# A change to a kernel

A Trainium2 kernel in raw Bass. Each change is traced through the code before it is run; then its result is given, and at the end why.

## The inputs

From the reference program:

~~~python
D_MODEL = 1024
BATCH = 1
SEQ = 1024
DEPTH = 1
NORM_EPS = 1e-6
GLA_HEADS = 4
GLA_DV = D_MODEL // GLA_HEADS
GLA_DK = GLA_DV // 2
GLA_QK = GLA_HEADS * GLA_DK
GLA_GATE_RANK = 16
GLA_GATE_NORM = 16.0
GLA_CHUNK = 16
MLSTM_HEADS = 4
MLSTM_DV = D_MODEL // MLSTM_HEADS
MLSTM_DK = MLSTM_DV // 2
MLSTM_QK = MLSTM_HEADS * MLSTM_DK
MLSTM_CHUNK = 64
MLSTM_GATE_CAP = 15.0
MLSTM_M_INIT = -1e30
GDN_HEADS = 8
GDN_DK = D_MODEL // GDN_HEADS
GDN_DV = D_MODEL // GDN_HEADS
GDN_QKV = GDN_HEADS * (2 * GDN_DK + GDN_DV)
GDN_CONV = 4
GDN_CHUNK = 64
N_BRANCHES = 3
D_FF = ((8 * D_MODEL + 3 * 256 - 1) // (3 * 256)) * 256
IN_SIZES = (GLA_QK, GLA_QK, D_MODEL, D_MODEL, GLA_GATE_RANK,
            MLSTM_QK, MLSTM_QK, D_MODEL, D_MODEL, MLSTM_HEADS, MLSTM_HEADS,
            GDN_QKV, D_MODEL, GDN_HEADS, GDN_HEADS,
            N_BRANCHES * D_MODEL)
D_IN = sum(IN_SIZES)
kernel_name = 'hybrid_gla_mlstm_gdn_adaln_block'
_drawn_inputs = setup_inputs
def setup_inputs(seed: int = 0) -> dict:
    key = jax.random.key(seed)
    ks = jax.random.split(key, 24)
    f32 = jnp.float32
    L = DEPTH
    def nrm(k, shape, scale):
        return jax.random.normal(k, shape, f32) * scale
    dt = jnp.exp(jax.random.uniform(ks[15], (L, GDN_HEADS), f32, math.log(1e-3), math.log(0.1)))
    return {
        'x': nrm(ks[0], (BATCH, SEQ, D_MODEL), 1.0),
        'c': nrm(ks[1], (BATCH, D_MODEL), 1.0),
        'ada_w': nrm(ks[2], (L, D_MODEL, 6 * D_MODEL), 0.5 * D_MODEL ** -0.5),
        'ada_b': nrm(ks[3], (L, 6 * D_MODEL), 0.02),
        'norm_mix': 1.0 + nrm(ks[4], (L, D_MODEL), 0.05),
        'norm_ffn': 1.0 + nrm(ks[5], (L, D_MODEL), 0.05),
        'w_in': nrm(ks[6], (L, D_MODEL, D_IN), D_MODEL ** -0.5),
        'gla_w_g2': nrm(ks[7], (L, GLA_GATE_RANK, GLA_QK), GLA_GATE_RANK ** -0.5),
        'gla_b_g2': nrm(ks[8], (L, GLA_QK), 0.1),
        'gla_norm': 1.0 + nrm(ks[9], (L, GLA_DV), 0.05),
        'ml_i_bias': nrm(ks[10], (L, MLSTM_HEADS), 0.1),
        'ml_f_bias': jnp.linspace(3.0, 6.0, MLSTM_HEADS, dtype=f32) + nrm(ks[11], (L, MLSTM_HEADS), 0.1),
        'ml_norm': 1.0 + nrm(ks[12], (L, MLSTM_DV), 0.05),
        'gdn_conv': nrm(ks[13], (L, GDN_CONV, GDN_QKV), GDN_CONV ** -0.5),
        'gdn_a_log': jnp.log(jax.random.uniform(ks[14], (L, GDN_HEADS), f32, 1.0, 16.0)),
        'gdn_dt_bias': dt + jnp.log(-jnp.expm1(-dt)),
        'gdn_norm': 1.0 + nrm(ks[16], (L, GDN_DV), 0.05),
        'w_out': nrm(ks[17], (L, D_MODEL, D_MODEL), D_MODEL ** -0.5),
        'w_ffn_up': nrm(ks[18], (L, D_MODEL, 2 * D_FF), D_MODEL ** -0.5),
        'w_ffn_down': nrm(ks[19], (L, D_FF, D_MODEL), D_FF ** -0.5),
        'norm_final': 1.0 + nrm(ks[20], (D_MODEL,), 0.05),
    }
def setup_inputs(seed=0):
    import zlib
    import numpy as np
    out = dict(_drawn_inputs(seed))
    spreads = {}
    factors = {'norm_mix': 3.428,
     'norm_ffn': 3.828,
     'gla_w_g2': 3.17,
     'gla_b_g2': 8.0,
     'gla_norm': 8.0,
     'ml_i_bias': 64.0,
     'ml_norm': 47.427,
     'gdn_norm': 8.0}
    for name, (base, spread) in spreads.items():
        noise = np.random.default_rng([zlib.crc32(name.encode()), seed]).standard_normal(out[name].shape)
        drawn = base * np.exp(spread * noise) if base else spread * noise
        out[name] = jnp.asarray(drawn.astype(out[name].dtype))
    for name, factor in factors.items():
        out[name] = (out[name] * factor).astype(out[name].dtype)
    return out
~~~

## The kernel

This version passes the check below. Parts that the changes do not touch are left out, as marked.

~~~python
import math
from contextlib import ExitStack
import concourse.bass as bass
from concourse import mybir
F32 = mybir.dt.float32
F32R = mybir.dt.float32r
ALU = mybir.AluOpType
ACT = mybir.ActivationFunctionType
ds = bass.ds
P = 128
D = 1024
S = 1024
EPS = 1e-6
KT = D // P
NT = S // P
GLA_H, GLA_DK, GLA_DV, GLA_RANK, GLA_GATE_NORM, SUB = 4, 128, 256, 16, 16.0, 16
ML_H, ML_DK, ML_DV, ML_CAP, ML_M_INIT = 4, 128, 256, 15.0, -1e30
GDN_H, GDN_DK, GDN_DV, GDN_TAPS = 8, 128, 128, 4
# ... lines 19 to 32 left out
    def __init__(self, sem, step=1):
        self.sem, self.step, self.n = sem, step, 0
# ... lines 35 to 48 left out
def _build(ctx, nc, x, c, ada_w, ada_b, norm_mix, norm_ffn, w_in, gla_w_g2, gla_b_g2, gla_norm,
# ... lines 50 to 58 left out
    def sem(name):
        if name in cleared:
            sems[name] = cleared.pop(name)
        elif name not in sems:
            spare = len(sems) + len(cleared) < MAX_SEMS
            sems[name] = ctx.enter_context(nc.semaphore(name)) if spare else cleared.pop(next(iter(cleared)))
        return sems[name]
# ... lines 66 to 112 left out
    def token_major(bank, t, buf, n0, n1, steps, n_out=0):
# ... lines 114 to 118 left out
    def feature_major(bank, half, buf, n0, steps, n=P):
# ... lines 120 to 144 left out
    gdn_m = part_of(feat_region, 3072, NT, GDN_DV)
# ... lines 146 to 158 left out
    wts = pair_buf[:, 0 * P:4 * P].rearrange("p (c n) -> p c n", c=2)
    at = pair_buf[:, 4 * P:8 * P].rearrange("p (c n) -> p c n", c=2)
    qdec = pair_buf[:, 12 * P:14 * P].rearrange("p (c n) -> p c n", c=2)
# ... lines 162 to 166 left out
    vnew = pair_buf[:, 19 * P:20 * P]
    state_d = mb("state_d", [P, P])
    junk = mb("junk", [P, 256])
    ybuf = mb("ybuf", [P, 2, 256])
    rs = mb("rs", [P, 4])
# ... lines 172 to 195 left out
    gb, rate, c_sig, ss_x, rstd_x, vec_col = (junk[:, o:o + n] for o, n in ((0, 24), (24, 8), (32, 8), (40, 8), (48, 8),
# ... lines 197 to 223 left out
    M = banks[2:8]
# ... lines 225 to 330 left out
        slot, bank = m % ADA_SLOTS, banks[6 + m % 2]
# ... lines 332 to 339 left out
        bank = banks[ADA_COL_BANKS[m]]
# ... lines 341 to 357 left out
        bank = banks[ADA_COL_BANKS[m]]
# ... lines 359 to 423 left out
    def prologue_act(act, step):
        A = nc.scalar.activation
        def x_norm(t):
            act.wait_ge(sem(f"rows_in{t}"), 16)
            step(A(sq_out, x_rows[:, t], ACT.Square, accum_out=ss_x[:, t:t + 1]))
# ... lines 429 to 433 left out
        step(A(c_sig, c_col, ACT.Exp, scale=-1.0), "c_exp")
# ... lines 435 to 458 left out
    def prologue_dve(dve, step):
# ... lines 460 to 470 left out
        step(dve.memset(ybuf[:], 0.0))
# ... lines 472 to 536 left out
        A = nc.scalar.activation
# ... lines 538 to 560 left out
    def lead_dve(dve, step, b):
        tt = dve.tensor_tensor
        if b == 12:
# ... lines 564 to 566 left out
            step(tt(capped, pg[:, :, 16:24], over_tiles(gb[:, 0:8]), ALU.add), "lead_dve")
            step(tt(raw_g[:, :, 0:8], pg[:, :, 24:32], over_tiles(gb[:, 8:16]), ALU.add))
# ... lines 569 to 574 left out
        elif b == 18:
            dve.wait_ge(sem("lead_act"), LEAD_ACT["soft"])
            step(tt(max_g, max_g, exp_g, ALU.add))
# ... lines 578 to 594 left out
        elif b == 32:
# ... lines 596 to 599 left out
            step(tt(ml_g[:, 1], capped[:, :, 0:ML_H], cum_m, ALU.subtract))
            step(dve.tensor_copy(ml_g[:, 2, 1:NT], m_end[:, 0:NT - 1]))
            step(tt(mx[:, 0], tot_m, m_end, ALU.subtract))
            step(dve.tensor_scalar(mx[:, 2], m_col, -1.0, None, ALU.mult))
            step(dve.tensor_scalar(ml_g[:, 0], ml_g[:, 0], LN_DK, None, ALU.add))
            step(tt(mx[:, 1], mx[:, 0], ml_g[:, 2], ALU.add))
            step(tt(mx[:, 0], mx[:, 0], ml_g[:, 1], ALU.add), "lead_dve")
        elif b == 36:
            step(dve.memset(pm, 0.0))
            dve.wait_ge(sem("lead_pe"), LEAD_PE["m"])
            step(dve.memset(vg[:, :, GLA_DV:GLA_DV + 1], 1.0))
    MOD_W = 512
    mod_ring = kt_sub[:, 0].rearrange("p (s a) n -> p s (a n)", s=2)
    mod_acc = kt_sub[:, 1, 2:6].rearrange("p a n -> p (a n)")
    mod_row = mod_ring[0:1, 0]
    MOD_AT = [6 + 4 * k for k in range(KT)]
    MOD_SUM_AT = (43, 46)
    def mod_part(i):
        part, half = 2 + i // 2, i % 2
        return part, half, part % 3 == 2
    def mod_loads(slot, i):
        return KT // 2 * i + (sum(mod_part(n)[2] for n in range(i)) if slot == 0 else 0)
    def mod_sp(sp, i, r):
        part, half, as_row = mod_part(i)
        o = part * D + half * MOD_W
        for k in range(KT):
            if r == (MOD_AT[k - 2] + 1 if k >= 2 else k):
                if k >= 2:
                    sp.wait_ge(sem("mod_acc"), KT * i + k - 1)
                elif i == 0:
                    sp.wait_ge(sem("conv_silu"), 2)
                else:
                    sp.wait_ge(sem("g_sc"), NT * i)
# ... lines 633 to 638 left out
        if as_row and r == MOD_SUM_AT[1] + 4:
# ... lines 640 to 644 left out
    def mod_pe(pe, i, r):
        part, half, as_row = mod_part(i)
        if r == MOD_SUM_AT[0]:
# ... lines 648 to 655 left out
        elif as_row and r == MOD_SUM_AT[1]:
# ... lines 657 to 659 left out
    def mod_dve(dve, step, i, r):
# ... lines 661 to 670 left out
                                              ALU.add), "mod_acc")
        for n in range(2 if as_row else 1):
            if r == MOD_SUM_AT[n] + 2:
                dve.wait_ge(sem("mod_sum"), i + mod_stores(i) + n + 1)
                if as_row:
                    piece = mod_row[:, n * 256:(n + 1) * 256]
                    dve.wait_ge(sem("mod_in0"), 16 * mod_loads(0, i + 1))
                    step(dve.tensor_tensor(piece, piece, M[5][0:1, 256:512], ALU.add), "mod_row")
                else:
                    dst = mod_col[:, 3 if part == 3 else 2, 4 * half:4 * half + 4]
                    step(dve.tensor_tensor(dst, dst, M[5][:, 256:260], ALU.add))
                    if part == 4:
                        step(dve.tensor_tensor(dst, dst, gain_ffn[:, 4 * half:4 * half + 4], ALU.mult))
# ... lines 684 to 690 stand in the diff
        return LB + i * (B1 + B2)
    def p2(i):
        return p1(i) + B1
    def branch(i):
        return "gla" if i < GLA_H else "ml"
    groups, units, spans = [], [], []
    def add_group(halves, width, kind, n, i, r=0):
        groups.append((halves, width))
        units.extend((len(groups) - 1, kind, m, i, r) for m in range(n))
    def add_gdn(i):
        first = len(units)
        qk, v, zg = gdn_cols(i + 1)
        add_group(qk, P, "gqk", 4, i)
        add_group(v, 64, "gv", 2, i)
        add_group(zg, P, "zg", NT, i)
        spans.append((p2(i), [1] * B2, first, len(units)) if i >= 0 else (0, [1] * LB, 0, len(units)))
    units.extend((None, "small", half, -1, 0) for half in range(2))
    add_gdn(-1)
    for i in range(N_IT):
# ... lines 710 to 713 left out
        spans.append((p1(i), [1] * B1, first, len(units)))
        if i < N_IT - 1:
# ... lines 716 to 720 left out
    units.extend((OUT0 + j, "out", t, N_IT - 1, j) for j in range(2) for t in range(NT))
    AHEAD = 3
    units.extend((OUT0 + 2, "out", t, N_IT - 1, 2) for t in range(AHEAD))
    for t in range(NT):
        if t >= AHEAD:
            units.append((OUT0 + 2, "out", t, N_IT - 1, 2))
        units.append((OUT0 + 3, "out", t, N_IT - 1, 3))
        units.append((None, "o2", t, N_IT - 1, 0))
    spans.append((p2(N_IT - 1), [1] * TAIL, first, len(units)))
# ... lines 730 to 758 left out
    QK = {i: min(u for u in range(N_UNITS) if units[u][1] == "qk" and units[u][3] == i) for i in range(N_IT)}
    GDN = {i: min(u for u in range(N_UNITS) if units[u][1] == "gqk" and units[u][3] == i) for i in range(-1, N_IT - 1)}
# ... lines 761 to 789 left out
    def out_unit(pe, u, s0, s1):
        g, kind, t, _, j = units[u]
        cols = slice(t * P, t * P + P)
        for s in range(s0, s1):
# ... lines 794 to 798 left out
            if s == 0:
                pe.wait_ge(sem("gt_lo"), 2 * t + 2)
# ... lines 801 to 820 left out
        A = nc.scalar.activation
# ... lines 822 to 856 left out
    def dve_unit(dve, step, u, stage):
# ... lines 858 to 860 left out
        if kind == "zg":
            factor, raw, gain = gdn_m[:, n], mg[:, n, 0:P], gain_d[:]
# ... lines 863 to 909 left out
            step(nc.scalar.activation(hi[:, 0:6], raw[:, 0:6], ACT.Copy), "w_hi")
        else:
            step(nc.scalar.activation(hi, raw, ACT.Copy), "w_hi")
    def split_lo(dve, step, g, h, part):
        hi, lo, raw = (w[:, 4 * part:4 * part + 4] for w in halves_of(g, h))
        dve.wait_ge(sem("w_hi"), 2 * g + h + 1)
        if part and OUT0 <= g < OUT0 + 2:
            o2_hi, o2_lo = o2_part(g, h)
            step(dve.tensor_tensor(o2_lo, raw[:, 2:4], o2_hi.bitcast(F32), ALU.subtract))
            hi, lo, raw = hi[:, 0:2], lo[:, 0:2], raw[:, 0:2]
        step(dve.tensor_tensor(lo, raw, hi.bitcast(F32), ALU.subtract), "w_lo")
    def pair(ap, b, r):
        return ap.rearrange("p c (n r b) -> p c n r b", r=2, b=b)[:, :, :, r, :]
# ... lines 923 to 930 stand in the diff
        if part == 0:
            if d == 0:
                pe.wait_ge(sem("conv_silu"), 2 * (i + 1))
                if i:
                    pe.wait_ge(sem("g_scd"), NT * i)
            if D_:
                pe.wait_ge(sem("gdn_at"), D_)
            for c in range(2):
                t = (2 * d + c) * P
                last = mm(M[0][:, c * 256:c * 256 + 256], kq[:, 0, t:t + P], kq[:, :, t:t + P], start=True,
                          stop=True)
            last.then_inc(sem("gdn_kq"), 1)
        elif part == 1:
            if d == 0:
                pe.wait_ge(sem("gate_pre"), i + 1)
                if i > GLA_H:
                    pe.wait_ge(sem("ml_eq"), NT * (i - GLA_H))
                    pe.wait_ge(sem("ml_w"), NT * (i - GLA_H))
            if D_:
                pe.wait_ge(sem("gdn_eq"), D_)
            for c in range(2):
                for q in range(2):
                    last = mm(M[1][:, (2 * c + q) * P:(2 * c + q + 1) * P],
                              gq[:, q, 2 * d + c:2 * d + c + 1].broadcast_to([P, P]), ident[:], start=True,
                              stop=True)
            last.then_inc(sem("gdn_row"), 1)
        else:
            if d == 0:
                pe.wait_ge(sem("conv_v"), i + 1)
                if i:
                    pe.wait_ge(sem("g_kend"), NT * i)
            if D_:
                pe.wait_ge(sem("gdn_kv"), D_)
            for n, src in enumerate((kq[:, 0], v_t[:])):
                for c in range(2):
                    t = (2 * d + c) * P
                    last = nc.tensor.transpose(M[2][:, (2 * n + c) * P:(2 * n + c + 1) * P], src[:, t:t + P],
                                               ident[:])
            last.then_inc(sem("gdn_tr"), 1)
    def gdn_front_dve(dve, step, i, d):
        dve.wait_ge(sem("gdn_row"), PAIRS * i + d + 1)
        step(dve.tensor_tensor(wts[:].rearrange("p c (q t) -> p c q t", q=2),
                               M[1][:].rearrange("p (c q t) -> p c q t", c=2, q=2),
                               neg_mask[:].unsqueeze(1).broadcast_to([P, 2, 2, P]), ALU.add), "gdn_w")
    def gdn_front_act(act, step, i, d):
        act.wait_ge(sem("gdn_w"), PAIRS * i + d + 1)
        for c in range(2):
            t = 2 * d + c
            step(nc.scalar.activation(wts[:, c], wts[:, c], ACT.Exp, bias=gq[:, 2, t:t + 1]), "gdn_e" if c else None)
    def gdn_pe(pe, i, d, j):
        mm = nc.tensor.matmul
        xmt = xmt2[d % 2]
        D_ = PAIRS * i + d
        if d < PAIRS - 1 and TILE0 <= j < TILE0 + 3:
            gdn_front_pe(pe, i, d + 1, j - TILE0)
        if LEVEL0 <= j < TILE0:
            v, phase = divmod(j - LEVEL0, 2)
            b = LEVELS[v]
            if phase == 0:
                if v == 0 and d == 0 and i:
                    pe.wait_ge(sem("g_y"), NT * i)
                pe.wait_ge(sem("gdn_x"), 6 * D_ + v + 1)
                pe.wait_ge(sem("gdn_xt"), 7 * D_ + v + 1)
                for c in range(2):
                    last = mm(M[3][:, c * 64:c * 64 + 64], at[:, c, 0:P], one(xm[:, c], b, 0), start=True, stop=True)
                last.then_inc(sem("gdn_p"), 1)
            else:
                pe.wait_ge(sem("gdn_pm"), 6 * D_ + v + 1)
# ... lines 999 to 1005 left out
        elif j >= TILE0:
            c, s = divmod(j - TILE0, 3)
            t = 2 * d + c
            T = NT * i + t
            if s == 0:
                pe.wait_ge(sem("gdn_s"), T + i + 1)
                if t == 0 and i:
                    pe.wait_ge(sem("g_s"), (NT + 1) * i)
                mm(M[4][:, 0:P], kq[:, 0, t * P:t * P + P], state_d[:], start=True, stop=True) \
                    .then_inc(sem("gdn_ks"), 1)
            elif s == 1:
                pe.wait_ge(sem("gdn_r"), T + 1)
                pe.wait_ge(sem("gdn_xt"), 7 * D_ + 7)
                mm(M[4][:, P:2 * P], xmt[:, c], rhs[:], start=True, stop=True).then_inc(sem("gdn_vn"), 1)
            else:
                if T:
                    pe.wait_ge(sem("gdn_y"), T)
                if T == NT * N_IT - 2:
                    pe.wait_ge(sem("gt_lo"), 2 * GT_INNER)
                pe.wait_ge(sem("gdn_qd"), D_ + 1)
                mm(M[5][:, 0:P], qdec[:, c], state_d[:], start=True, stop=False)
                pe.wait_ge(sem("gdn_vv"), T + 1)
                mm(M[5][:, 0:P], at[:, c, P:2 * P], vnew[:], start=False, stop=True)
                mm(M[4][:, 2 * P:3 * P], kend[:, c], vnew[:], start=True, stop=True).then_inc(sem("gdn_os"), 1)
    def gdn_act(act, step, i, d, j):
        A = nc.scalar.activation
        D_ = PAIRS * i + d
        if d < PAIRS - 1 and j == TILE0 + 3:
            gdn_front_act(act, step, i, d + 1)
        if j == 0:
            act.wait_ge(sem("gdn_tr"), D_ + 1)
            if D_:
                act.wait_ge(sem("gdn_os"), 2 * D_)
                act.wait_ge(sem("gdn_r"), 2 * D_)
            for c in range(2):
                t = 2 * d + c
                step(A(kend[:, c], M[2][:, c * P:c * P + P], ACT.Copy, scale=gex[:, 1, t:t + 1]))
                step(A(vbeta[:, c], M[2][:, (2 + c) * P:(3 + c) * P], ACT.Copy, scale=gh[:, 2, t:t + 1]),
                     "gdn_kv" if c else None)
        elif j == 1:
            act.wait_ge(sem("gdn_row"), D_ + 1)
            step(A(qdec[:], M[1][:].rearrange("p (c q t) -> p c q t", c=2, q=2)[:, :, 1], ACT.Exp), "gdn_eq")
        elif j >= TILE0:
            c, s = divmod(j - TILE0, 3)
            T = NT * i + 2 * d + c
            if s == 1:
                act.wait_ge(sem("gdn_vn"), T + 1)
                step(A(vnew[:], M[4][:, P:2 * P], ACT.Copy), "gdn_vv")
            elif s == 2:
                act.wait_ge(sem("gdn_os"), T + 1)
                if T:
                    act.wait_ge(sem("gdn_y"), T)
                if T % NT == 0 and i:
                    act.wait_ge(sem("g_y"), NT * i)
                step(A(junk[:, 0:P], M[5][:, 0:P], ACT.Square, accum_out=rs[:, 0:1]))
                step(A(rs[:, 1:2], rs[:, 0:1], ACT.Ln, scale=1.0 / GDN_DV, bias=eps[:]))
                step(A(rs[:, 2:3], rs[:, 1:2], ACT.Exp, scale=-0.5), "gdn_rms")
    def stores(n):
        heads, rest = divmod(n // 2, NT)
        stored = sum(4 * (i == 0) + 4 * (1 <= i < GLA_H) for i in range(heads))
        if heads == 0:
            stored += min(rest, 4)
        elif heads < GLA_H:
            stored += max(rest - 4, 0)
        return stored, n // 2 - stored
    def stores_landed(eng, n):
        stored, added = stores(n)
        if stored:
            eng.wait_ge(sem(f"y_out{n % 2}"), 16 * stored)
        if added:
            eng.wait_ge(sem(f"y_add{n % 2}"), 16 * added)
    def y_free(dve, n):
        stores_landed(dve, n)
    def gdn_solve_dve(dve, step, i, d):
        D_ = PAIRS * i + d
        xmt = xmt2[d % 2]
        dve.wait_ge(sem("gdn_e"), D_ + 1)
        dve.wait_ge(sem("gdn_kq"), D_ + 1)
        if D_:
            dve.wait_ge(sem("gdn_q"), 6 * D_)
        step(dve.tensor_tensor(at[:, :, 0:P], M[0][:].rearrange("p (c n) -> p c n", c=2)[:, :, 0:P], wts[:, :, 0:P],
                               ALU.mult))
        step(dve.tensor_tensor(xmt[:], at[:, :, 0:P], pair_mask[:].unsqueeze(1).broadcast_to([P, 2, P]), ALU.mult))
        step(dve.tensor_tensor(xmt[:], xmt[:], ident[:].unsqueeze(1).broadcast_to([P, 2, P]), ALU.add), "gdn_xt")
        step(dve.transpose(xm.rearrange("p c n -> p (c n)"), xmt.rearrange("p c n -> p (c n)")), "gdn_x")
    def gdn_out_dve(dve, step, i, t):
        T = NT * i + t
        dve.wait_ge(sem("gdn_rms"), T + 1)
        dve.wait_ge(sem("sig_used"), gate_no[GDN[i - 1] + 6 + t] + 1)
        y_free(dve, 2 * NT * i + t)
        step(dve.scalar_tensor_tensor(ybuf[:, t % 2, 0:P], M[5][:, 0:P], rs[:, 2:3], gdn_m[:, t], ALU.mult, ALU.mult),
             "gdn_y")
    def gdn_dve(dve, step, i, d, j):
        tt, stt = dve.tensor_tensor, dve.scalar_tensor_tensor
        D_ = PAIRS * i + d
        xmt = xmt2[d % 2]
        if d < PAIRS - 1 and j == TILE0 + 2:
            gdn_front_dve(dve, step, i, d + 1)
        if d < PAIRS - 1 and j == TILE0 + 4:
# ... lines 1105 to 1120 stand in the diff
            def cols(o):
                return M[3][:, o:o + 128].rearrange("p (c n b) -> p c n b", c=2, b=b)
            if phase == 0:
# ... lines 1124 to 1129 stand in the diff
                            ALU.mult), "gdn_qd")
            else:
                dve.wait_ge(sem("gdn_q"), 6 * D_ + v + 1)
                if 2 * b == P // 2:
                    step(tt(pair(xm[:], b, 0), pair(xm[:], b, 0), cols(128), ALU.subtract), "gdn_x")
                step(tt(pair(xmt[:], b, 1), pair(xmt[:], b, 1), cols(256), ALU.subtract), "gdn_xt")
                if 2 * b <= BLOCK:
                    step(dve.transpose(xm.rearrange("p c n -> p (c n)"), xmt.rearrange("p c n -> p (c n)")), "gdn_x")
        elif j >= TILE0:
            c, s = divmod(j - TILE0, 3)
            t = 2 * d + c
            T = NT * i + t
            if s == 0:
                dve.wait_ge(sem("gdn_ks"), T + 1)
                dve.wait_ge(sem("gdn_kv"), D_ + 1)
                step(stt(rhs[:], M[4][:, 0:P], gq[:, 3, t:t + 1], vbeta[:, c], ALU.mult, ALU.add), "gdn_r")
            elif s == 2:
                dve.wait_ge(sem("gdn_os"), T + 1)
# ... lines 1148 to 1154 stand in the diff
            if n == 0:
                pe.wait_ge(sem("g2_in"), 16 * (i + 1))
                for u in range(2):
                    pe.wait_ge(sem(f"proj_read{u}"), 1)
            if 4 * i + n:
                pe.wait_ge(sem("gla_min"), 4 * i + n)
            nc.tensor.matmul(M[5][:, 256:512], w_g2[:], glr_t[:, n * 256:(n + 1) * 256], start=True,
                             stop=True).then_inc(sem("gla_g"), 1)
    def head_act(act, step, i, r):
        if branch(i) == "gla" and r - 1 in HEAD_AT:
            n = HEAD_AT.index(r - 1)
            N = 4 * i + n
            if i and n == 0:
# ... lines 1168 to 1174 left out
    def head_dve(dve, step, i, r):
        if branch(i) == "gla" and r - 1 in HEAD_AT:
            n = HEAD_AT.index(r - 1)
            dve.wait_ge(sem("gla_abs"), 4 * i + n + 1)
            step(dve.tensor_scalar(la[:, n * 256:(n + 1) * 256], M[5][:, 256:512], b_g2[:, i:i + 1], 0.0, ALU.add,
                                   ALU.min), "gla_min")
        if branch(i) == "gla" and r - 2 in HEAD_AT:
            n = HEAD_AT.index(r - 2)
# ... lines 1183 to 1185 left out
        if branch(i) == "gla" and r == ZERO_AT:
            step(dve.memset(M[0][:, 0:P], 0.0), "g_zero")
        if r == STATE_AT:
# ... lines 1189 to 1195 left out
        A = nc.scalar.activation
# ... lines 1197 to 1258 left out
        A = nc.scalar.activation
# ... lines 1260 to 1268 left out
            step(dve.tensor_tensor(dq[:, c % 2], M[1][:, 0:P], neg_mask[:, 1], ALU.add), "ml_w")
        else:
            dve.wait_ge(sem("ml_eq"), C - ML_C0 + 1)
            if c == 0:
                for n in (0, 1):
                    dve.wait_ge(sem(f"proj_read{(QK[i] + n) % 2}"), (QK[i] + n) // 2 + 1)
            step(dve.tensor_tensor(qd[:, C % 3], qg[:, c * P:c * P + P], qd[:, C % 3], ALU.mult), "ml_qd")
    def chunk_pe(pe, i, c, stage):
        mm = nc.tensor.matmul
        br, C = branch(i), NT * i + c
        cs = slice(c * P, c * P + P)
        n = GLA_DV if br == "gla" else GLA_DV + 1
        if stage == 0:
            if c == 0:
                pe.wait_ge(sem("gdn_at"), PAIRS * (i + 1))
                pe.wait_ge(sem("gdn_eq"), PAIRS * (i + 1))
                pe.wait_ge(sem("gdn_kv"), PAIRS * (i + 1))
            if C:
                pe.wait_ge(sem("g_scd"), C)
                pe.wait_ge(sem("g_kend"), C)
            if br == "gla":
                pe.wait_ge(sem("gla_prep"), C + 1)
                if c == 0:
                    pe.wait_ge(sem("g_zero"), i + 1)
                for m in range(P // SUB):
                    n_s = SUB * (m + 1)
                    mm(M[0][0:n_s, m * SUB:n_s], kt_sub[:, c % 2, m, 0:n_s], dq[:, c % 2, m * SUB:n_s], start=True,
                       stop=True)
                nc.tensor.transpose(M[2][:, 0:P], ke[:, c % 2], ident[:]).then_inc(sem("g_sc"), 1)
            else:
                mm(M[0][:, 0:P], kg[:, cs], qg[:, cs], start=True, stop=True)
                nc.tensor.transpose(M[2][:, 0:P], kg[:, cs], ident[:]).then_inc(sem("g_sc"), 1)
        else:
# ... lines 1302 to 1305 left out
            if c == 0:
                pe.wait_ge(sem("gdn_s"), (NT + 1) * (i + 1))
# ... lines 1308 to 1313 left out
    def chunk_act(act, step, i, c, stage):
        A = nc.scalar.activation
# ... lines 1316 to 1324 left out
        else:
# ... lines 1326 to 1328 left out
            if c == 0:
                act.wait_ge(sem("gdn_y"), NT * (i + 1))
            step(A(junk[:], M[3][:, 0:GLA_DV], ACT.Square, accum_out=rs[:, 0:1]))
            if br == "gla":
                step(A(rs[:, 1:2], rs[:, 0:1], ACT.Ln, scale=1.0 / GLA_DV, bias=eps[:]))
                step(A(rs[:, 2:3], rs[:, 1:2], ACT.Exp, scale=-0.5), "g_rms")
            else:
                step(A(rs[:, 1:2], M[3][:, GLA_DV:GLA_DV + 1], ACT.Abs), "ml_den")
                act.wait_ge(sem("ml_ms"), C - ML_C0 + 1)
                step(A(rs[:, 2:3], rs[:, 2:3], ACT.Ln, scale=1.0 / GLA_DV, bias=eps[:]))
                step(A(rs[:, 2:3], rs[:, 2:3], ACT.Exp, scale=-0.5), "g_rms")
    def chunk_dve(dve, step, i, c, stage):
        tt, stt = dve.tensor_tensor, dve.scalar_tensor_tensor
        br, C = branch(i), NT * i + c
        n = GLA_DV if br == "gla" else GLA_DV + 1
        if stage == 0:
# ... lines 1345 to 1347 left out
            if br == "gla":
                step(tt(sc[:], M[0][:, 0:P], tri[:], ALU.mult), "g_scd")
            else:
                dve.wait_ge(sem("ml_e"), C - ML_C0 + 1)
                step(tt(sc[:], M[0][:, 0:P], dq[:, c % 2], ALU.mult), "g_scd")
        elif stage == 1:
# ... lines 1354 to 1358 left out
            if br == "ml":
                dve.wait_ge(sem("ml_den"), C - ML_C0 + 1)
                step(tt(rs[:, 1:2], rs[:, 1:2], mh[:, 5, c:c + 1], ALU.max))
                step(dve.reciprocal(rs[:, 3:4], rs[:, 1:2]))
                step(tt(rs[:, 2:3], rs[:, 3:4], rs[:, 3:4], ALU.mult))
                step(tt(rs[:, 2:3], rs[:, 2:3], rs[:, 0:1], ALU.mult), "ml_ms")
        else:
            dve.wait_ge(sem("g_rms"), C + 1)
            if br == "ml":
                step(tt(rs[:, 2:3], rs[:, 2:3], rs[:, 3:4], ALU.mult))
            if i == N_IT - 1 and c >= 2:
# ... lines 1370 to 1372 left out
            step(stt(ybuf[:, c % 2], M[3][:, 0:GLA_DV], rs[:, 2:3], mg[:, c], ALU.mult, ALU.mult), "g_y")
            if i == N_IT - 1:
                dve.wait_ge(sem("part_in"), 16 * (6 if c < 6 else NT))
                step(tt(ybuf[:, c % 2], ybuf[:, c % 2], y_part[:, c], ALU.add), "y_sum")
    CONV_AT = {}
    for i in GDN:
        q, k, v = (unit_done[GDN[i] + 2 * j + 1] - p2(i) + 2 for j in range(3))
        CONV_AT[i] = (q, k, v)
        assert k >= q + 4 and v >= max(k + 4, q + 13)
# ... lines 1382 to 1409 left out
    def conv_act(act, step, i, r):
        A = nc.scalar.activation
        for j in range(3):
# ... lines 1413 to 1436 left out
            elif o == SQ and j < 2:
                act.wait_ge(sem("conv_silu"), 2 * (i + 1) + j + 1)
                step(A(e, (kq[:, 1], kq[:, 0])[j], ACT.Square), "conv_sq")
    def conv_pe(pe, i, r):
        for j in range(2):
            if r == CONV_AT[i][j] + SS:
                pe.wait_ge(sem("conv_sq"), 2 * (i + 1) + j + 1)
                if j == 0 and i >= 0:
                    pe.wait_ge(sem("gdn_y"), NT * (i + 1))
# ... lines 1446 to 1458 left out
    def gates_dve(dve, step, i, r):
        tt, stt = dve.tensor_tensor, dve.scalar_tensor_tensor
# ... lines 1461 to 1464 left out
        if r == GATES_AT[i] + 1:
# ... lines 1466 to 1473 left out
            step(tt(gq[:, 0], gex[:, 0], gh[:, 1], ALU.add))
            step(tt(gex[:, 1], gh[:, 3], gq[:, 2], ALU.add))
# ... lines 1476 to 1479 left out
    after = {g: unit_done[u] + 1 for g, u in last_unit.items()}
# ... lines 1481 to 1494 left out
    def place(b):
        if b < LB:
            return -1, None, b - (LB - B2)
        i, r = divmod(b - LB, B1 + B2)
        if i == N_IT:
            i, r = N_IT - 1, r + B1 + B2
        return (i, r, None) if r < B1 else (i, None, r - B1)
    def chunk_at(b, offset):
        for i in range(N_IT):
            c, s = divmod(b - p2(i) - offset, CHUNK2)
            if s == 0 and 0 <= c < NT:
                return i, c
        return None
    def gdn_store_at(b):
        i, r1, r2 = place(b)
        if r2 == 1 and i >= 0:
            return i, NT - 1
        for t in range(NT - 1):
            if r1 == PAIR * (t // 2) + TILE0 + 4 + 3 * (t % 2):
                return i, t
        return None
    P2_LAST = p2(N_IT - 1)
    GT_INNER = 5
    GT_AT = {}
    for t in range(NT):
        u = next(u for u in range(N_UNITS) if units[u][1:] == ("rg", t, N_IT - 1, 1))
        b = max(unit_done[u] + 1, max(GT_AT.values(), default=0) + 1, 0 if t < GT_INNER else P2_LAST + 2)
        GT_AT.update({(t, 0): b, (t, 1): b + 1})
    assert GT_AT[GT_INNER - 1, 1] < P2_LAST - 4
    O2_DONE = [unit_done[unit_of("o2", t)] for t in range(NT)]
    NRM0 = O2_DONE[3] + 4
    NRM_AT = [NRM0 + o for o in (0, 2, 3, 4, 5, 6, 7, 8)]
    NRM_BANKS = [M[n] for n in (1, 1, 0, 2, 1, 0, 2, 1)] + [M[n] for n in (2, 3, 4, 5, 2, 3, 4, 5)]
    NORM_AT = {O2_DONE[t] + 2: t for t in range(5)}
    NORM_AT.update({max(O2_DONE[t] + 2, NRM_AT[-1] + t - 4): t for t in (5, 6)})
    assert len(NORM_AT) == 7 and max(NORM_AT) < BEATS and NRM_AT[-1] + 2 < BEATS
    YT_PE, YT_SPLIT = 8, 8
    assert all(P2_LAST + CHUNK2 * t + YT_PE <= next(b for b in range(BEATS) for v, s0, s1 in fill[b]
                                                 if v == unit_of("out", t, 2) and s1 > 18) for t in range(NT))
    H0 = 2 * KT
    def gt_load(sp, t):
        o = 0
        for ap, n in gt_pieces(t):
            sp.dma_start(ap[:, 0:n], y_dram[t * P:t * P + P, o:o + n]).then_inc(sem(f"gt_in{t % 2}"), 16)
            o += n
# ... lines 1540 to 1544 left out
    def part_load(sp, t):
        stores_landed(sp, 2 * NT * (N_IT - 1) + t + 2)
        sp.dma_start(y_part[:, t], y_dram[t * P:t * P + P, EARLY_N:D]).then_inc(sem("part_in"), 16)
    def tail_sp(sp, b):
        r = b - P2_LAST
        if r == -28:
            for q in range(2):
                stores_landed(sp, 2 * NT * (N_IT - 1) + q)
# ... lines 1553 to 1556 left out
        for t in range(2, 6):
            if b == GT_AT[t - 2, 1] + 1:
# ... lines 1559 to 1561 left out
        if at_ and at_[0] == N_IT - 1 and at_[1] < 6:
# ... lines 1563 to 1566 left out
        if r == 1:
            sp.wait_ge(sem("gdn_y"), NT * N_IT)
# ... lines 1569 to 1572 left out
        if r == 4:
            sp.wait_ge(sem("gt_up"), 2 * 6)
            sp.wait_ge(sem("sig_used"), N_GATES)
            gt_load(sp, 7)
            x_load(sp, 4, 0, 256)
            for t in range(NT):
                x_load(sp, t, 256, D)
            for t in (6, 7):
                part_load(sp, t)
    def gather_pe(pe, b, tiles):
        for t in tiles:
            for q in range(2):
                if b == GT_AT[t, q]:
                    n = 2 * t + q
                    if q == 0:
                        pe.wait_ge(sem(f"gt_in{t % 2}"), gt_loaded(t))
                    pe.wait_ge(sem("gdn_y"), NT * N_IT - (2 if t < GT_INNER else 0))
                    if n:
                        pe.wait_ge(sem("gt_lo"), n)
                    for j, k in enumerate(range(4 * q, min(4 * q + 4, EARLY_K))):
                        tp = nc.tensor.transpose(M[5][:, j * P:j * P + P], gt_src(t, k), ident[:])
                    tp.then_inc(sem("gt_up"), 1)
    def tail_pe(pe, b):
        gather_pe(pe, b, range(GT_INNER, NT))
        at_ = chunk_at(b, YT_PE)
        if at_ and at_[0] == N_IT - 1:
            c = at_[1]
            pe.wait_ge(sem("y_sum"), c + 1)
            pe.wait_ge(sem("gt_lo"), 2 * NT)
            if c:
                pe.wait_ge(sem("yt_lo"), c)
            for j in range(2):
                tp = nc.tensor.transpose(M[5][:, j * P:j * P + P], ybuf[:, c % 2, j * P:j * P + P], ident[:])
# ... lines 1606 to 1610 left out
    def tail_act(act, step, b):
        A = nc.scalar.activation
        for t in range(NT):
            for q, n in ((0, 4), (1, 2)):
                if b == GT_AT[t, q] + 1:
# ... lines 1616 to 1618 left out
        if at_ and at_[0] == N_IT - 1:
# ... lines 1620 to 1626 left out
    def tail_dve(dve, step, b):
        for t in range(NT):
            for q, n in ((0, 4), (1, 2)):
                if b == GT_AT[t, q] + 1:
                    dve.wait_ge(sem("gt_hi"), 2 * t + q + 1)
                    cols = (slice(None), slice(4 * q, 4 * q + n), slice(t * P, t * P + P))
                    step(dve.tensor_tensor(h_lo[cols], by_k(M[5], n), h_hi[cols].bitcast(F32), ALU.subtract), "gt_lo")
        at_ = chunk_at(b, YT_SPLIT)
        if at_ and at_[0] == N_IT - 1:
# ... lines 1636 to 1643 left out
    def norm_act(act, step, t):
        A = nc.scalar.activation
# ... lines 1646 to 1650 left out
        step(A(normed[t], rows_t, ACT.Square, accum_out=ss_n[:, t:t + 1]))
        step(A(ss_n[:, t:t + 1], ss_n[:, t:t + 1], ACT.Ln, scale=1.0 / D, bias=eps[:]))
        step(A(rstd_n[:, t:t + 1], ss_n[:, t:t + 1], ACT.Exp, scale=-0.5))
        step(A(normed[t], rows_t, ACT.Copy, scale=rstd_n[:, t:t + 1]), "normed")
    def nrm_pe(pe, n):
        half, k = divmod(n, KT)
        bank = NRM_BANKS[n]
        pe.wait_ge(sem("normed"), 4 * half + 4)
        before = [q for q in range(n) if NRM_BANKS[q] is bank]
        if before:
            pe.wait_ge(sem("h_lo"), H0 + before[-1] + 1)
        elif bank is M[0]:
            pe.wait_ge(sem("g_scd"), NT * N_IT)
        elif bank is M[1]:
            pe.wait_ge(sem("ml_eq"), NT * (N_IT - GLA_H))
        elif bank is M[2]:
            pe.wait_ge(sem("g_kend"), NT * N_IT)
        elif bank is M[3]:
            pe.wait_ge(sem("g_y"), NT * N_IT)
        elif bank is M[4]:
            pe.wait_ge(sem("g_s"), (NT + 1) * N_IT)
# ... lines 1672 to 1795 left out
    def ffn_act(act, step):
        A = nc.scalar.activation
# ... lines 1798 to 1809 left out
        for t in range(NT):
            act.wait_ge(sem("down_read"), 2 * NT * (F_STEPS - 1) + 2 * t + 2)
            step(A(e_flat, x1[:, t], ACT.Square, accum_out=ss_f[:, t:t + 1]))
# ... lines 1813 to 1851 left out
    with nc.Block() as block:
        @block.sync
        def _(sp):
            prologue_sp(sp)
            for b in range(BEATS + 1):
                i, r1, r2 = place(b)
# ... lines 1858 to 1876 left out
                if at_ and at_[0] == 0:
                    i, t = at_
                    sp.wait_ge(sem("gdn_y"), NT * i + t + 1)
                    sp.dma_start(y_dram[t * P:t * P + P, 0:GLA_DV], ybuf[:, t % 2]).then_inc(sem(f"y_out{t % 2}"), 16)
                at_ = chunk_at(b, OUTPUT + 3)
                if at_ and 1 <= at_[0] < GLA_H:
                    i, t = at_
                    sp.wait_ge(sem("g_y"), NT * i + t + 1)
                    sp.dma_start(y_dram[t * P:t * P + P, i * GLA_DV:(i + 1) * GLA_DV], ybuf[:, t % 2]) \
# ... lines 1886 to 1888 left out
        def _(pool):
            constants_pool(pool)
            step = Steps(pool, "pool_step")
            for b in range(BEATS + 1):
                at_ = gdn_store_at(b)
                if at_ and at_[0]:
                    i, t = at_
                    pool.wait_ge(sem("gdn_y"), NT * i + t + 1)
                    pool.dma_start(y_dram[t * P:t * P + P, i * P:i * P + P], ybuf[:, t % 2, 0:P],
                                   accum_op=ALU.add).then_inc(sem(f"y_add{t % 2}"), 16)
                at_ = chunk_at(b, OUTPUT + 3)
                if at_ and not 1 <= at_[0] < GLA_H and at_[0] < N_IT - 1:
# ... lines 1901 to 1903 left out
                    pool.dma_start(y_dram[t * P:t * P + P, f * GLA_DV:(f + 1) * GLA_DV], ybuf[:, t % 2],
# ... lines 1905 to 1910 left out
        def _(pe):
            prologue_pe(pe)
            for b in range(BEATS):
                i, r1, r2 = place(b)
                if i < 0:
                    lead_pe(pe, b)
                if r1 is not None:
                    gdn_pe(pe, i, *divmod(r1, PAIR))
                    head_pe(pe, i, r1)
                    mod_pe(pe, i, r1)
                for offset, stage in ((SCORES, 0), (OUTPUT, 1)):
                    at_ = chunk_at(b, offset)
                    if at_:
                        chunk_pe(pe, *at_, stage)
                at_ = chunk_at(b, ML_PREP_PE)
                if at_ and branch(at_[0]) == "ml":
# ... lines 1927 to 1934 stand in the diff
                gather_pe(pe, b, range(GT_INNER))
            ffn_pe(pe)
        @block.scalar
        def _(act):
            step = Steps(act, "act_step")
            nc.scalar.preload_act_table_set("natural_log_exp_and_others")
            prologue_act(act, step)
            for b in range(BEATS):
                i, r1, r2 = place(b)
                if i < 0:
                    lead_act(act, step, b)
                if b == LB:
                    act.wait_ge(sem("gain_in"), 96)
                if r2 is not None:
                    for u in units_at.get(b - 1, ()):
                        act_unit(act, step, u)
                if r1 is not None:
                    gdn_act(act, step, i, *divmod(r1, PAIR))
                    head_act(act, step, i, r1)
                for offset, stage in ((SCORES, 0), (OUTPUT, 1)):
                    at_ = chunk_at(b, offset)
                    if at_:
                        chunk_act(act, step, *at_, stage)
                at_ = chunk_at(b, ML_PREP_ACT)
                if at_ and branch(at_[0]) == "ml":
                    ml_prep_act(act, step, *at_)
                for stage in range(2):
                    at_ = chunk_at(b, PREP_ACT + stage)
                    if at_ and branch(at_[0]) == "gla":
                        prep_act(act, step, *at_, stage)
                for g, h in split_at.get(b, ()):
                    split_hi(act, step, g, h)
# ... lines 1967 to 1973 stand in the diff
                    for u in units_at.get(b - 1, ()):
                        act_unit(act, step, u)
                    if r1 in ZG_AT:
                        zg_act(act, step, i, ZG_AT.index(r1))
            ffn_act(act, step)
        @block.vector
        def _(dve):
            step = Steps(dve, "dve_step")
            prologue_dve(dve, step)
            for b in range(BEATS):
                i, r1, r2 = place(b)
                if i < 0:
                    lead_dve(dve, step, b)
                if b == LB:
                    dve.wait_ge(sem("gain_in"), 96)
                if r1 is not None:
                    gdn_dve(dve, step, i, *divmod(r1, PAIR))
                    head_dve(dve, step, i, r1)
                    mod_dve(dve, step, i, r1)
                if r2 == 0 and i >= 0:
                    gdn_out_dve(dve, step, i, NT - 1)
                for offset, stage in ((SCORES, 0), (OUTPUT, 1), (OUTPUT + 2, 2)):
                    at_ = chunk_at(b, offset)
                    if at_:
                        chunk_dve(dve, step, *at_, stage)
                for stage in range(2):
                    at_ = chunk_at(b, PREP_DVE + stage)
                    if at_ and branch(at_[0]) == "gla":
                        prep_dve(dve, step, *at_, stage)
                for stage in range(2):
                    at_ = chunk_at(b, ML_PREP_DVE[stage])
                    if at_ and branch(at_[0]) == "ml":
                        ml_prep_dve(dve, step, *at_, stage)
# ... lines 2007 to 2013 stand in the diff
                tail_dve(dve, step, b)
                for stage in range(3):
                    for u in units_at.get(b - 2 - stage, ()):
                        if units[u][1] == "rg":
                            dve_unit(dve, step, u, stage)
                    if r1 is not None and r1 - 1 - stage in ZG_AT:
                        dve_unit(dve, step, GDN[i - 1] + 6 + ZG_AT.index(r1 - 1 - stage), stage)
                for g, h in split_at.get(b + 1, ()):
                    if g >= OUT0:
                        split_gate(dve, step, g, h)
                for part in (1, 0):
                    for g, h in split_at.get(b - 1 - part, ()):
                        split_lo(dve, step, g, h, part)
# ... lines 2027 to 2054 left out
~~~

## The check

Each version is built for the chip and then run in the instruction-level simulator with its race detector on. The run must end, and the outputs must be finite and agree with the reference within bounds. A version can fail by a data race, a semaphore race, a deadlock, NaN or inf, wrong values, a read of memory that it has not written, or a refusal by the build. The simulator fills memory that was never written with NaN and refuses most reads of bytes that still belong to an earlier tile.

## Change 1, to the kernel above

~~~diff
--- before.py
+++ after.py
@@ -684,7 +684,7 @@
         if as_row and r == B1 - 10 and branch(i) == "gla":
             dve.wait_ge(sem("gates_out"), 16 * (mod_stores(i) + 1))
     N_IT = GDN_H
-    B1, B2, PAIR, CHUNK2, TAIL = 76, 42, 19, 5, 46
+    B1, B2, PAIR, CHUNK2, TAIL = 72, 42, 18, 5, 46
     LB = 52
     BEATS = LB + N_IT * (B1 + B2) - B2 + TAIL + 1
     def p1(i):
@@ -923,8 +923,9 @@
     def one(ap, b, r):
         return ap.rearrange("p (n r b) -> p n r b", r=2, b=b)[:, :, r, :]
     PAIRS = NT // 2
-    LEVEL0 = 1
+    LEVEL0 = 0
     TILE0 = LEVEL0 + 2 * len(LEVELS)
+    FRONT0 = B2 - 5
     def gdn_front_pe(pe, i, d, part):
         mm = nc.tensor.matmul
         D_ = PAIRS * i + d
@@ -1105,16 +1106,7 @@
             gdn_solve_dve(dve, step, i, d + 1)
         if j == TILE0 + 3:
             gdn_out_dve(dve, step, i, 2 * d)
-        if j == 0:
-            if d == 0:
-                step(dve.memset(state_d[:], 0.0), "gdn_s")
-            if D_:
-                dve.wait_ge(sem("gdn_os"), 2 * D_)
-            step(tt(at[:, :, P:2 * P], M[0][:].rearrange("p (c n) -> p c n", c=2)[:, :, P:2 * P], wts[:, :, P:2 * P],
-                    ALU.mult), "gdn_at")
-            if d:
-                gdn_out_dve(dve, step, i, 2 * d - 1)
-        elif LEVEL0 <= j < TILE0:
+        if LEVEL0 <= j < TILE0:
             v, phase = divmod(j - LEVEL0, 2)
             b = LEVELS[v]
             n = 64 // b
@@ -1124,6 +1116,15 @@
                 dve.wait_ge(sem("gdn_p"), 6 * D_ + v + 1)
                 mask = level_mask[:, v].rearrange("p (n b) -> p n b", b=b).unsqueeze(1).broadcast_to([P, 2, n, b])
                 step(tt(pair(pm[:, v], b, 0), cols(0), mask, ALU.mult), "gdn_pm")
+                if v == 0:
+                    if d == 0:
+                        step(dve.memset(state_d[:], 0.0), "gdn_s")
+                    if D_:
+                        dve.wait_ge(sem("gdn_os"), 2 * D_)
+                    step(tt(at[:, :, P:2 * P], M[0][:].rearrange("p (c n) -> p c n", c=2)[:, :, P:2 * P],
+                            wts[:, :, P:2 * P], ALU.mult), "gdn_at")
+                    if d:
+                        gdn_out_dve(dve, step, i, 2 * d - 1)
                 if v == 2:
                     dve.wait_ge(sem("gdn_eq"), D_ + 1)
                     step(tt(qdec[:], qdec[:], kq[:, 1, 2 * d * P:2 * (d + 1) * P].rearrange("p (c t) -> p c t", c=2),
@@ -1148,7 +1149,7 @@
                 step(stt(state_d[:], state_d[:], gex[:, 2, t:t + 1], M[4][:, 2 * P:3 * P], ALU.mult, ALU.add),
                      "gdn_s")
     HEAD_AT = [6, 10, 25, 29]
-    ZERO_AT, STATE_AT = 60, 66
+    ZERO_AT, STATE_AT = 57, 62
     def head_pe(pe, i, r):
         if branch(i) == "gla" and r in HEAD_AT:
             n = HEAD_AT.index(r)
@@ -1927,8 +1928,8 @@
                     ml_prep_pe(pe, *at_)
                 if r2 is not None and i < N_IT - 1:
                     conv_pe(pe, i, r2)
-                    if r2 >= B2 - 4 and r2 < B2 - 1:
-                        gdn_front_pe(pe, i + 1, 0, r2 - (B2 - 4))
+                    if FRONT0 <= r2 < FRONT0 + 3:
+                        gdn_front_pe(pe, i + 1, 0, r2 - FRONT0)
                 tail_pe(pe, b)
                 for u, s0, s1 in fill[b]:
                     fill_unit(pe, u, s0, s1)
@@ -1967,7 +1968,7 @@
                 if r2 is not None and i < N_IT - 1:
                     gates_act(act, step, i, r2)
                     conv_act(act, step, i, r2)
-                    if r2 == B2 - 1:
+                    if r2 == FRONT0 + 3:
                         gdn_front_act(act, step, i + 1, 0)
                 tail_act(act, step, b)
                 if r1 is not None:
@@ -2007,7 +2008,7 @@
                 if r2 is not None and i < N_IT - 1:
                     gates_dve(dve, step, i, r2)
                     conv_dve(dve, step, i, r2)
-                    if r2 == B2 - 2:
+                    if r2 == FRONT0 + 2:
                         gdn_front_dve(dve, step, i + 1, 0)
                     if r2 == B2 - 1:
                         gdn_solve_dve(dve, step, i + 1, 0)
~~~

### Trace

1. The diff in order.
 - B1 76→72 and PAIR 19→18. p1, p2, BEATS and the spans move.
 - LEVEL0 1→0, so TILE0 drops by one. FRONT0 = B2-5 = 37 is new.
 - `gdn_dve`: the j == 0 block (memset of state_d/gdn_s, the `at` right half from M[0]/gdn_at, the odd tile's `gdn_out_dve` from M[5]) moves into level 0, phase 0, after gdn_pm.
 - ZERO_AT 60→57 (M[0], g_zero) and STATE_AT 66→62.
 - The first pair's front on PE moves from r2 = 38..40 to 37..39, on ACT from 41 to 40, and on DVE from 40 to 39. The solve stays at 41.
 - HEAD_AT = [6, 10, 25, 29], MOD_AT and MOD_SUM_AT = (43, 46) are untouched.

2. Sizes. The counts `6 * D_ + v + 1` give six levels. Old TILE0 = 1+12 = 13 and a pair is 13+6 = 19 beats; new TILE0 = 12 and a pair is 18. Four pairs make 72 = B1. Pairs start at r = 0, 18, 36, 54 (before: 0, 19, 38, 57).

3. Does the moved j = 0 block make a cycle inside a head? For d = 1, j = 0, PE waits `gdn_x` and `gdn_xt`. Both come from `gdn_solve_dve` at j == TILE0+4 of pair 0, which also ran on DVE before. PE writes M[3] and raises gdn_p; DVE takes gdn_p, writes pm, waits `gdn_os` 2*D_ (PE at j = 17 of pair 0, already issued), then raises gdn_at. `gdn_out_dve` waits gdn_rms, which ACT raises at j = 17. No wait there points forward.

4. Are M[3] and wts safe? The new gdn_p matmul overwrites M[3][0:128]. Its last readers are the pm products, and solve's gdn_xt follows them in the Vector program. wts is rewritten by `gdn_front_dve` at j = TILE0+2 of the same pair, after the `at` product at j = 0. M[0] is refilled only after `pe.wait_ge(sem("gdn_at"), D_)`. These stay covered.

5. memset of state_d: PE first reads state_d at j = 12 under `pe.wait_ge(sem("gdn_s"), T + i + 1)`, and the memset at j = 0 still supplies that count. ZERO_AT 57 is j = 3 of pair 3, after its gdn_at at r = 54, so the M[0] memset follows that product on Vector.

6. The head boundary. At i > 0, d = 0, PE at r1 = 0 waits `g_y` NT*i before gdn_p, and DVE at r1 = 0 waits gdn_p in `gdn_dve` before its `chunk_dve` call. If the last chunk's stage 2 fell on r1 = 0, that would be a cycle. It runs at p2 + OUTPUT + 2 + 35, and OUTPUT's value is left out. Likewise `g_scd` at r2 = 37 needs SCORES + 35 ≤ 37, and SCORES is left out too. Both remain open and carry no verdict.

7. The stores: gdn_store_at gives r1 = 18*(t//2) + 16 + 3*(t%2). t = 0 is r 16 (`gdn_out_dve` at j = 15); t = 1 is r 19 (at r 18); t = 6 is r 70, below 72. Every store keeps its `gdn_y` wait.

8. Do the unmoved heads still fall in the level beats? For a GLA head, PE writes M[5][:, 256:512] in `head_pe` at r = 6, 10, 25, 29, and the readers act one beat later (`r - 1 in HEAD_AT`). Old positions within a pair were 6, 10, 6, 10, with reads at j = 7, 11, 7, 11, all below 13. New positions are 6, 10, 7, 11, with reads at j = 7, 11, 8 and 12. The last read, at r = 30, now sits at j = 12 = TILE0.

9. The order on DVE at r = 30: `gdn_dve` is called first and runs s = 0, raising gdn_r from M[4]. Then `head_dve` waits `gla_abs` and reads `M[5][:, 256:512]` for gla_min. Thus gdn_r precedes this read in program order. In the passing code the read was at j = 11, before gdn_r of j = 13, so `pe.wait_ge(sem("gdn_r"), T + 1)` covered it.

10. What orders PE's next write of bank M[5]? Take i = 0, d = 1, c = 0, T = 2.
 - j = 13: PE waits gdn_r 3 and gdn_xt 14, both raised before the gla_min read.
 - j = 14: PE waits `gdn_y` 2 (DVE at j = 0), `gdn_qd` 2 (level 2), then issues `mm(M[5][:, 0:P], qdec[:, c], state_d[:], start=True, stop=False)`.
 - The wait on gdn_vv stands after that matmul.
 No printed wait needs gla_min 4 or gla_abs 4 first. `pe.wait_ge(sem("gla_min"), 4 * i + n)` appears only at the next head matmul.

11. Are the disjoint columns a defence? The accesses cover columns 0:128 and 256:512 of one 2 KiB bank, all 128 partitions. The Trainium skill's PSUM page states that a TensorE write and a VectorE or ScalarE access in the same bank and quadrant collide even at disjoint columns, and that the hardware does not arbitrate. The Abs on ACT (gla_abs) at r = 30 follows a `gdn_act` that does nothing at s = 0, and gdn_vv arrives too late to cover it.

12. Could something else close it? `mod_pe` acts at r = 43 and 46, not at 30..32. Fill units at r = 30 and 31 may wait on projection reads; those lines are left out, and of their waits only one that leads back, directly or through ACT, to gla_min's own or a later Vector increment would order gla_min. In time, the read probably ends about a beat before the PE write, but nothing printed orders them.

13. The same slip recurs in `mod_dve`. MOD_SUM_AT[1] + 2 = 48 was j = 10 of pair 2 and is now 48-36 = 12. For a row part, DVE reads `M[5][0:1, 256:512]` after `gdn_dve` raised gdn_r, while PE writes M[5][:, 0:P] at j = 14 (r = 50) with no wait on "mod_row" printed there. The n = 0 read at r = 45, j = 9, remains before gdn_r and is safe.

14. The reverse direction: could the head matmul at r = 25 meet the previous pair's M[5][:, 0:P] reads? Tile 1's `gdn_y` is at r = 18, between level 0's gdn_pm and level 1's. PE at j = 3 waits level 1's gdn_pm, so gdn_y has completed by j = 7. That side is ordered.

15. Forecast: the moved block itself holds up. The unmoved HEAD_AT and MOD_SUM_AT slide two reads of bank M[5] past the gdn_r that ordered them, and PE's qdec matmul into that bank is then unordered, first at head 0, r = 32. A race is the likeliest first failure. A hang at the head boundary is second, resting on unseen offsets.

Verdict before the run: it fails with a data race (chance of passing: 14 in 100).

### Result

The version failed with a data race.

~~~text
PsumBankConflict: PSUM bank conflict (core 0): PE WRITE(bank7) and the earlier DVE READ(bank7) both use PSUM bank 7, partitions 0-31, and nothing orders them: the earlier instruction is DVE instruction #252 and engine PE is only synchronized with DVE instructions through #251.
Prior Instruction I-25994 : DVE TensorScalarPtr wait:S[gla_abs]>=4 out=[dt.float32@feat_region_set+4864:[[9216, 128], [1, 256]]] in=[dt.float32@bank7_set+256:[[512, 128], [1, 256]], dt.float32@b_g2_set:[[4, 128], [1, 1]], 0] op0=AluOpType.add reverse0=False op1=AluOpType.min reverse1=False apply_transpose=False is_tensor_scalar_addr=False is_scalar_tensor_tensor=False is_tensor_tensor_scan=False negate_second_output=False  update:S[gla_min]++1
Current Instruction I-2961 :  PE Matmult wait:S[gdn_qd]>=2 out=[dt.float32@bank7_set:[[512, 128], [1, 128]]] in=[dt.float32@state_d_set:[[128, 128], [1, 128]], dt.float32@feat_region_set+8192:[[9216, 128], [1, 128]]] start_tensor_calc=True stop_tensor_calc=False tile_size=(128, 128) tile_position=(0, 0) 
~~~

## Trying a fix

Steps 8 to 10 found this: DVE #252 is the `gla_min` read with `gla_abs` 4, the PE matmul is `qdec` under `gdn_qd` 2, and #251 is likely `gdn_r` 3. The repair must put that read before `gdn_r`; step 13's `mod_dve` read needs the same.

~~~diff
--- before.py
+++ after.py
@@ -614,5 +614,5 @@
     mod_row = mod_ring[0:1, 0]
     MOD_AT = [6 + 4 * k for k in range(KT)]
-    MOD_SUM_AT = (43, 46)
+    MOD_SUM_AT = (41, 44)
     def mod_part(i):
         part, half = 2 + i // 2, i % 2
@@ -1149,5 +1149,5 @@
                 step(stt(state_d[:], state_d[:], gex[:, 2, t:t + 1], M[4][:, 2 * P:3 * P], ALU.mult, ALU.add),
                      "gdn_s")
-    HEAD_AT = [6, 10, 25, 29]
+    HEAD_AT = [6, 10, 24, 28]
     ZERO_AT, STATE_AT = 57, 62
     def head_pe(pe, i, r):
~~~

The last GLA read moves to r = 29 and the last mod read to r = 46, positions 11 and 10 of their pairs, before `gdn_r` at position 12, which PE awaits before `qdec`. The sums still follow `MOD_AT`'s last beat, 34. The main risk is a hidden head-boundary deadlock: PE needs `g_y` before `gdn_p`, while DVE now takes `gdn_p` at r1 = 0. It exists if `OUTPUT` is 5, so confidence is moderate. Chance of passing: 54 in 100.

The patched version deadlocked.

~~~text
DeadlockException: Deadlock detected!
simulate(): machine quiescent with 6 timeline(s) still parked — deadlock:
  Core 0: DVE waits for PE, PE waits for DVE.
  Core 0: DVE is stuck at I-33770 (TensorScalarPtr, kernel.py:1149): gdn_os (Sem197) is 62 and must be >= 63. PE I-14416 (Matmult, kernel.py:1030) would add 1, but comes 3 instructions after I-14412, where PE is stuck; 1 more instruction would add to it.
  Core 0: PE is stuck at I-14412 (EventSemaphore, just before kernel.py:1027): gt_lo (Sem209) is 9 and must be >= 10. DVE I-33776 (TensorTensor, kernel.py:1634) would add 1, but comes 4 instructions after I-33770, where DVE is stuck; 6 more instructions would add to it.
[cut]
~~~

### A second try, on top of the first

The first race is gone: the run now reaches head 7, T = 62. Step 6's head boundaries held. PE at r = 68, which is P2_LAST - 4, waits `gt_lo` 10 before the `qdec` matmul, so `gdn_os` stays 62. DVE waits for 63 in that beat's `gdn_dve`; its tenth `gt_lo` comes later, in `tail_dve` at GT_AT[4, 1] + 1. The assert allows r = 67 at most, and the stuck DVE shows at least 67, so 67 it is: one beat late. Shortening `B1` likely shifted the projection fill against the pair. This try starts the inner gathers one beat earlier. `gather_pe` for tiles below `GT_INNER` follows `fill_unit` in PE's beat, so it may run in the beat `unit_done[u]`, still after the projection. Tiles from `GT_INNER` keep their beats. The assert is tightened to match.

~~~diff
--- before.py
+++ after.py
@@ -1520,7 +1520,7 @@
     for t in range(NT):
         u = next(u for u in range(N_UNITS) if units[u][1:] == ("rg", t, N_IT - 1, 1))
-        b = max(unit_done[u] + 1, max(GT_AT.values(), default=0) + 1, 0 if t < GT_INNER else P2_LAST + 2)
+        b = max(unit_done[u] + (t >= GT_INNER), max(GT_AT.values(), default=0) + 1, 0 if t < GT_INNER else P2_LAST + 2)
         GT_AT.update({(t, 0): b, (t, 1): b + 1})
-    assert GT_AT[GT_INNER - 1, 1] < P2_LAST - 4
+    assert GT_AT[GT_INNER - 1, 1] < P2_LAST - 5
     O2_DONE = [unit_done[unit_of("o2", t)] for t in range(NT)]
     NRM0 = O2_DONE[3] + 4
~~~

The inner chain should move one beat, placing the tenth `gt_lo` at r = 67, before DVE's wait at r = 68. `gt_up` still follows the last projection of the tile, so ACT may overwrite `h_hi`. The risks are a first gather before r = 54, where `gdn_y` 62 is raised, though likely about r = 57; a meaning of `unit_done` other than the fill beat; and faults in the tail that the deadlock hid. Chance of passing: 74 in 100.

The patched version passed the check.

The run confirms both tries together. It was not run on a chip. The head reads precede `gdn_r` again, and the tenth `gt_lo` precedes Vector's wait for `gdn_os` 63. `B1`, `PAIR` and the moved block stay. Given up are two of the nine beats between `MOD_AT`'s last and the first sum. "still after the projection" guessed at left-out `unit_done`. No run tested `MOD_SUM_AT` alone, and the tighter assert only guards. The first try's "must" is too strict: a wait on `gla_min` by PE before that `qdec` matmul would order the read as well; it was not tried.

## Why change 1 failed

The deciding rule for the race, bank rather than columns, is on the Trainium skill's PSUM page, which reports errors and wrong data when such accesses overlap, even on disjoint columns. Before the change, the read preceded gdn_r in Vector order, so PE's existing wait covered it too. A run on a chip can thus go wrong; whether these two overlap there was not run.

The second fault needs a different rule: an increment that another engine awaits must not stand, on its own engine, behind a wait for what that other engine does only after its own wait. In one beat `gdn_dve` runs before `tail_dve`, so a split in PE's waiting beat is already too late. The old assert allowed just that beat. The passing kernel before the change must have had room there, since it did not hang; that the shorter phase removed it is inferred, because the lines that set `unit_done` are left out.

The trace in hindsight. Steps 8 to 10 decided the first failure and hold.

Step 4 is false in "Its last readers are the pm products": bank M[3] is read later by the subtractions of `cols(128)` and `cols(256)`, and at a head boundary by the "g_y" product over `M[3][:, 0:GLA_DV]`. Waits on gdn_xt and g_y cover these.

Step 3's "No wait there points forward" rested on unprinted `sig_used` increments. Step 11's Abs read and step 12's fill units rested on left-out lines. Step 13's second race was not reported by any run; the patched version reads at j = 10.

Step 6's boundary doubts are settled by the runs: the first patch got through every head boundary. Step 15 ranked a hang second, but placed it there. The hang seen after the race was mended came from `GT_AT` in head 7, which the trace did not check.

To carry over. When a pair's length and its tile start change, recompute every fixed beat list that shares a PSUM bank with it modulo the new length, and check that each access by another engine is still ordered before the next writer, as the gla_min read is by preceding, on its own engine, the increment that the writer waits for. Then recheck beats derived from other work: within one beat, the order of calls decides whether an awaited increment comes before its engine blocks.
